# A change to a kernel

A Trainium2 kernel in Tile. Each change is traced through the code before it is run; then its result is given, and at the end why.

## The inputs

From the reference program:

~~~python
D_MODEL = 1024
BATCH = 1
SEQ = 1024
DEPTH = 1
GRID_W = 64
CTX_LEN = 256
CHUNK = 64
NORM_EPS = 1e-6
F_TINY = 1e-30
DN_HEADS = 4
DN_DK = 128
DN_DV = 128
DN_QK = DN_HEADS * DN_DK
DN_V = DN_HEADS * DN_DV
CONV_K = 3
HG_HEADS = 4
HG_DK = 128
HG_DV = 128
HG_K = HG_HEADS * HG_DK
HG_V = HG_HEADS * HG_DV
N_GROUPS = 4
EXPERTS_PER_GROUP = 8
N_EXPERTS = N_GROUPS * EXPERTS_PER_GROUP
TOP_K_IN_GROUP = 2
D_EXPERT = D_MODEL // 2
MOE_BLOCK = 128
IN_SIZES = (2 * DN_QK + DN_V, DN_V, 2 * DN_HEADS, 2 * DN_HEADS, HG_K, 2 * HG_K, HG_V, HG_V, 2 * D_MODEL)
IN_SPLITS = tuple(sum(IN_SIZES[:i + 1]) for i in range(len(IN_SIZES) - 1))
N_IN = sum(IN_SIZES)
kernel_name = 'hybrid_deltanet_hgrn2_hmoe_dit'
F32 = jnp.float32
~~~

The reference program's inputs, by name, type and shape:

~~~text
x: float32 [1, 1024, 1024]
c: float32 [1, 1024]
ctx: float32 [1, 256, 1024]
c_ctx: float32 [1024]
w_ada: float32 [1, 1024, 6144]
b_ada: float32 [1, 6144]
g_mix: float32 [1, 1024]
g_ffn: float32 [1, 1024]
g_final: float32 [1024]
w_in: float32 [1, 1024, 6672]
dn_conv: float32 [1, 3, 1536]
dn_a_log: float32 [1, 2, 4]
dn_dt_bias: float32 [1, 2, 4]
dn_norm_g: float32 [1, 128]
hg_lb_logits: float32 [1, 512]
hg_norm_g: float32 [1, 128]
w_br_dn: float32 [1, 512, 1024]
w_br_hg: float32 [1, 512, 1024]
w_out: float32 [1, 1024, 1024]
w_router_grp: float32 [1, 1024, 4]
b_router_grp: float32 [1, 4]
w_router_exp: float32 [1, 1024, 32]
b_router_exp: float32 [1, 32]
w_exp_gate: float32 [1, 32, 1024, 512]
w_exp_up: float32 [1, 32, 1024, 512]
w_exp_down: float32 [1, 32, 512, 1024]
~~~

## The kernel

This version passes the check below. Parts that the changes do not touch are left out, as marked.

~~~python
import math
from contextlib import ExitStack
import numpy as np
import concourse.bass as bass
import concourse.tile as tile
from concourse import mybir
from concourse.masks import make_identity
from concourse._compat import with_exitstack
F32 = mybir.dt.float32
F32R = mybir.dt.float32r
I32 = mybir.dt.int32
U32 = mybir.dt.uint32
AF = mybir.ActivationFunctionType
ALU = mybir.AluOpType
PSUM = bass.MemoryType.PSUM
DRAM = bass.MemoryType.DRAM
P = 128
D = 1024
KT = 8
NC = 256
NL = 1024
NT = NC + NL
NE = 32
H = 4
EPS = 1e-6
F_TINY = 1e-30
C_Q, C_K, C_V, C_Z, C_BA = 0, 512, 1024, 1536, 2048
C_HQ, C_HF, C_HI, C_HG, C_GD, C_GH = 2064, 2576, 3600, 4112, 4624, 5648
# ... lines 29 to 34 left out
        same = p // 64 == q // 64
# ... lines 36 to 56 left out
    at, arr, n = {}, [], 0
    for key, m in parts.items():
        m = np.broadcast_to(np.asarray(m, np.float32), (P, m.shape[1]))
        at[key] = (n, m.shape[1])
# ... lines 61 to 63 left out
MASK_AT, MASKS = _masks()
@with_exitstack
def trunk_kernel(ctx, tc, x, c, ctxt, c_ctx, w_ada, b_ada, g_mix, g_ffn, g_final, w_in, dn_conv,
# ... lines 67 to 70 left out
    def mm(o, l, r, st=True, sp=True, **kw):
        return nc.tensor.matmul(o, l, r, start=st, stop=sp, **kw)
    def act(o, i, f, **kw):
        return nc.scalar.activation(o, i, f, **kw)
    def tt(e, o, a, b, op):
        return e.tensor_tensor(o, a, b, op=op)
    V, G, S = nc.vector, nc.gpsimd, nc.scalar
    LOG_EXP, EXP_TANH = "natural_log_exp_and_others", "exp_and_others"
    def rsqrt(y, x, t):
        act(y, x, AF.Ln)
        act(y, y, AF.Exp, scale=-0.5)
        V.scalar_tensor_tensor(t, y, -0.5, y, op0=ALU.mult, op1=ALU.mult)
        tt(V, t, t, x, ALU.mult)
        V.scalar_tensor_tensor(y, t, 1.5, y, op0=ALU.add, op1=ALU.mult)
    def rsqrt_few(y, x):
        tt(G, y, x, mhalf[:, :x.shape[1]], ALU.pow)
    def table(name):
        tc.keep_in_program_order(S.preload_act_table_set(name))
    def pool(stack, name, bufs=1, side="left"):
        return stack.enter_context(tc.tile_pool(name=name, bufs=bufs, side=side, reuse_waits="tile"))
    cst = pool(ctx, "cst")
    ps = ctx.enter_context(tc.tile_pool(name="ps", bufs=6, space=PSUM))
    psp = ctx.enter_context(tc.tile_pool(name="psp", bufs=2, space=PSUM))
    dram = ctx.enter_context(tc.tile_pool(name="dram", bufs=1, space=DRAM))
    def bank(name, shape=None):
        t = ps.tile([P, 512], F32, tag="ps", name=name)
        return t
    HALF = [slice(0, 64), slice(64, 128)]
    QUAD = [slice(32 * r, 32 * r + 32) for r in range(4)]
    ident = cst.tile([P, P], F32, name="ident")
    make_identity(nc, ident)
    ones = cst.tile([P, P], F32, name="ones")
    V.memset(ones, 1.0)
    mhalf = cst.tile([P, H], F32, name="mhalf")
    V.memset(mhalf, -0.5)
    NM2 = 6 * P
    mk = cst.tile([P, MASKS.shape[1] - NM2], F32, name="mk")
    def bm(name, d):
        a, n = MASK_AT[name, d]
        return mk[:, a - NM2:a - NM2 + n]
    modT = cst.tile([P, 48, 2], F32, name="modT")
# ... lines 112 to 115 left out
    hT = [(hl.tile([P, KT, NL], F32R, name="hl%d" % i), hc.tile([P, KT, NC], F32R, name="hc%d" % i)) for i in range(2)]
    def h_at(i, k, s0, n):
        return hT[i][1][:, k, s0:s0 + n] if s0 < NC else hT[i][0][:, k, s0 - NC:s0 - NC + n]
    winv = w_in[0].rearrange("(k p) f -> p k f", p=P)
    def load_w(view, c0, n, nk=KT):
        raw = wp.tile([P, KT, P], F32, name="wraw", bufs=2)
        nc.sync.dma_start(raw[:, :nk, :n], view[:, :, c0:c0 + n])
        hi = wp.tile([P, KT, P], F32R, name="whi")
        act(hi[:, :nk, :n], raw[:, :nk, :n], AF.Copy)
        lo = wp.tile([P, KT, P], F32R, name="wlo")
        tt(V, lo[:, :nk, :n], raw[:, :nk, :n], hi[:, :nk, :n].bitcast(F32), ALU.subtract)
        return hi, lo
    G1 = cst.tile([P, KT, 2], F32, name="G1")
    wv = w_ada[0].rearrange("(k p) f -> p k f", p=P)
    with tc.tile_pool(name="pa", bufs=2, reuse_waits="tile") as pa:
        cr = pa.tile([16, P], F32, name="cr", bufs=1)
        nc.sync.dma_start(cr[0:8, :], c[0].rearrange("(r p) -> r p", p=P))
        nc.sync.dma_start(cr[8:16, :], c_ctx.rearrange("(r p) -> r p", p=P))
        def load_rows():
            rows = pa.tile([P, P], F32, name="rows", bufs=1)
            nc.sync.dma_start(rows[0:48, :], b_ada[0].rearrange("(r p) -> r p", p=P))
            nc.sync.dma_start(rows[48:56, :], g_mix[0].rearrange("(r p) -> r p", p=P))
            nc.sync.dma_start(rows[56:64, :], g_ffn[0].rearrange("(r p) -> r p", p=P))
            for t in range(3):
                nc.sync.dma_start(rows[64 + 12 * t:76 + 12 * t, :], dn_conv[0, t].rearrange("(r p) -> r p", p=P))
            nc.sync.dma_start(rows[100:104, :], hg_lb_logits[0].rearrange("(r p) -> r p", p=P))
            nc.sync.dma_start(rows[104:105, :], dn_norm_g)
            nc.sync.dma_start(rows[105:106, :], hg_norm_g)
            return rows
        xin, wada = [], {}
        first_w = []
        def load_x(n):
            for t in range(len(xin), len(xin) + n):
                xin.append(pa.tile([P, D], F32, name="xt", bufs=6))
                nc.sync.dma_start(xin[t], ctxt[0][t * P:(t + 1) * P, :] if t < 2 else x[0][(t - 2) * P:(t - 1) * P, :])
        def load_ada(q):
            wada[q] = pa.tile([P, KT, 256], F32, name="wada", bufs=3)
            nc.sync.dma_start(wada[q], wv[:, :, q * 256:(q + 1) * 256])
        load_x(6)
        load_ada(4)
        rows = load_rows()
        sil = pa.tile([P, KT, 32], F32, name="sil", bufs=1)
# ... lines 158 to 162 left out
        silc = cst.tile([P, KT], F32, name="silc")
        V.tensor_copy(silc, sil[:, :, 0])
        fold = pa.tile([P, 2], F32, name="fold", bufs=1)
        V.tensor_reduce(fold, ident.rearrange("p (j a) -> p a j", a=32)[:, 0:2], axis=mybir.AxisListType.X, op=ALU.add)
        rs = cst.tile([P, 2, 10], F32, name="rs")
        xn = pa.tile([P, KT, NT], F32, name="xn", bufs=1)
        junk = hT[0][1].rearrange("p k n -> p (k n)")
        for t in range(10):
# ... lines 171 to 178 left out
            dg = pa.tile([P, P], F32, name="dg")
# ... lines 180 to 192 left out
        cols = cst.tile([P, 106], F32, name="cols")
# ... lines 194 to 225 left out
    lb = cst.tile([P, H], F32, name="lb")
    oml = cst.tile([P, H], F32, name="oml")
# ... lines 228 to 235 left out
    def hv(t):
        return t.rearrange("p (h f) -> p h f", h=H)
    def bc(ap, n):
        return ap.unsqueeze(2).to_broadcast([ap.shape[0], ap.shape[1], n])
    def bh(ap, n=H):
        return ap.unsqueeze(1).to_broadcast([P, n, ap.shape[1]])
    def pair_of(t, d):
        return t if d == 0 else (1 - t if t < 2 else 11 - t)
    def scr(name, shape):
        return dram.tile(shape, F32, name=name)
# ... lines 246 to 265 left out
    FULL = [(0, 256), (256, 512), (768, 512)]
    LAT = FULL[1:]
    def proj_parts(w, n, groups, evac):
        hi, lo = w
        for s0, N in groups:
            pt = psp.tile([P, 512], F32, name="pj")
# ... lines 272 to 280 left out
    def stream(chunks):
        w = load_w(winv, chunks[0][0], P)
        for i, (c0, f) in enumerate(chunks):
            nxt = load_w(winv, chunks[i + 1][0], P) if i + 1 < len(chunks) else None
            yield from f(w)
            w = nxt
    def woven(work, count, fill, total):
        done = n = 0
        for _ in work:
            n += 1
            while done < total * n // count:
                next(fill, None)
                done += 1
        while done < total:
            next(fill, None)
            done += 1
        return n
    def to_tm(pool, src, dst, h, bufs=1, scale=None, name="tm"):
        tm = pool.tile([P, 10, P], F32, name=name, bufs=bufs)
        for g0, n in ((0, 4), (4, 4), (8, 2)):
            pt = bank("ptm")
            for j in range(n):
                a = (g0 + j) * P
                nc.tensor.transpose(pt[:, j * P:(j + 1) * P], src(a), ident)
                yield
            pv = pt[:, :n * P].rearrange("p (a b) -> p a b", b=P)
            if scale is None:
                V.tensor_copy(tm[:, g0:g0 + n, :], pv)
            else:
                tt(V, tm[:, g0:g0 + n, :], pv, bc(scale[:, g0:g0 + n], P), ALU.mult)
        nc.sync.dma_start(dst[:, h * P:(h + 1) * P].rearrange("(t p) f -> p t f", p=P), tm)
    zr = wk.tile([P, 1283], F32, name="cb")[:, :1280]
    G.memset(zr, 0.0)
# ... lines 314 to 316 left out
    def dn_chunk(kind, h):
# ... lines 318 to 320 left out
        cb = wk.tile([P, 1283], F32, name="cb")
        for z in (0, 257, 1282):
            G.memset(cb[:, z:z + 1], 0.0)
        def pos(s0):
            return 1 + s0 if s0 < NC else 2 + s0
# ... lines 326 to 328 left out
        def post():
            a = 258 if lat_only else 1
            cv = wk.tile([P, 1283], F32, name="cv")
# ... lines 332 to 336 left out
            if kind < 2:
                act(cb[:, a:1282], o, AF.Square)
                dst = d_kq[1 - kind]
                if kind == 1:
                    nc.scalar.dma_start(dst[:, h, 0:NC], cv[:, 1:1 + NC])
                nc.scalar.dma_start(dst[:, h, NC:NT], cv[:, 258:1282])
            yield
            if kind < 2:
# ... lines 345 to 349 left out
                for j in range(lat_only, 4):
                    N = FOURTHS[j][1]
# ... lines 352 to 360 left out
    gsc = cst.tile([P, 2, 8], F32, name="gsc")
# ... lines 362 to 364 left out
    bet = cst.tile([P, 10, 8], F32, name="bet")
    gg = cst.tile([P, 10, 8], F32, name="gg")
    eg = cst.tile([P, 10, 8], F32, name="eg")
    er = cst.tile([P, 10, 8], F32, name="er")
    egl = cst.tile([P, 10, 2, 8], F32, name="egl")
    rkq = cst.tile([P, 2, 10, H], F32, name="rkq")
    rk, rq = rkq[:, 0], rkq[:, 1]
    rki = cst.tile([P, 10, H], F32, name="rki")
    rq2 = cst.tile([P, 10, H], F32, name="rq2")
    br = cst.tile([P, 10, 8], F32, name="br")
    br2 = cst.tile([P, 10, 8], F32, name="br2")
    def gates():
        raw = wp.tile([P, KT, P], F32, name="wraw", bufs=2)
        nc.sync.dma_start(raw[:, :, :16], winv[:, :, C_BA:C_BA + 16])
        both = wp.tile([P, KT, P], F32R, name="whi")
        act(both[:, :, 0:16], raw[:, :, :16], AF.Copy)
        tt(V, both[:, :, 16:32], raw[:, :, :16], both[:, :, 0:16].bitcast(F32), ALU.subtract)
        bq = wk.tile([32, NT], F32, name="row", bufs=1)
        for s0, N in FULL:
            pt = psp.tile([P, 512], F32, name="pj")
# ... lines 385 to 391 left out
        pv = wk.tile([P, 10, 16], F32, name="cat", bufs=1)
        V.tensor_copy(pv, pb[:, :, 0:16])
        tt(V, pv, pv, pb[:, :, 16:32], ALU.add)
        aa = wk.tile([P, 10, 8], F32, name="aa", bufs=1)
        ab = wk.tile([P, 10, 8], F32, name="ab", bufs=1)
        tt(V, aa, pv[:, :, 8:16], gsc[:, 1, :].unsqueeze(1).to_broadcast([P, 10, 8]), ALU.add)
        V.tensor_scalar(bet, pv[:, :, 0:8], -80.0, None, op0=ALU.max)
        act(bet, bet, AF.Exp, scale=-1.0)
        act(ab, aa, AF.Abs)
        act(ab, ab, AF.Exp, scale=-1.0)
        V.tensor_scalar(bet, bet, 1.0, None, op0=ALU.add)
        V.reciprocal(bet, bet)
        act(ab, ab, AF.Ln, bias=1.0)
        V.scalar_tensor_tensor(aa, aa, 0.0, ab, op0=ALU.max, op1=ALU.add)
        V.scalar_tensor_tensor(gg, aa, -1.0, gsc[:, 0, :].unsqueeze(1).to_broadcast([P, 10, 8]),
                               op0=ALU.mult, op1=ALU.mult)
        m2 = wk.tile([P, NM2], F32, name="m2", bufs=1)
        nc.sync.dma_start(m2, masks[:, :NM2])
        def b2(name, d):
            a, n = MASK_AT[name, d]
            return m2[:, a:a + n]
# ... lines 413 to 423 left out
    def norms():
        sk = wk.tile([P, 2, 10, H], F32, name="sk", bufs=1)
# ... lines 426 to 432 left out
        V.tensor_scalar(sk, sk, EPS, None, op0=ALU.add)
        act(rkq, sk, AF.Ln)
        act(rkq, rkq, AF.Exp, scale=-0.5)
        t_ = wk.tile([P, 2, 10, H], F32, name="skt", bufs=1)
        V.scalar_tensor_tensor(t_, rkq, -0.5, rkq, op0=ALU.mult, op1=ALU.mult)
        tt(V, t_, t_, sk, ALU.mult)
        V.scalar_tensor_tensor(rkq, t_, 1.5, rkq, op0=ALU.add, op1=ALU.mult)
# ... lines 440 to 448 left out
        rw = wk.tile([32, NT], F32, name="row", bufs=1)[:16, :]
        cat = wk.tile([P, 10, 16], F32, name="cat", bufs=1)
# ... lines 451 to 459 left out
    def dn_gram(p):
        lat = p >= 2
        tk = slice(p * P, (p + 1) * P)
        kq = s1.tile([P, H, 2, P], F32, name="kq", bufs=1)
# ... lines 464 to 472 left out
        for d in range(2):
            h4 = slice(d * 4, d * 4 + 4)
            i = d * 10 + pair_of(p, d)
            gm = s1.tile([P, H, 64], F32, name="gm")
# ... lines 477 to 482 left out
            dt = s1.tile([P, H, 64], F32, name="dt")
            act(dt.rearrange("p h i -> p (h i)"), pd[:, :256], AF.Exp)
            nb = s1.tile([P, H, 64], F32, name="nb")
            tt(G, nb, bh(bm("nst", d)), bc(br2[:, p, h4], 64), ALU.mult)
            an = s1.tile([P, H, 64], F32, name="an")
# ... lines 488 to 491 left out
            if lat:
                lr = s1.tile([P, H, 64], F32, name="lr")
                tt(G, lr, bh(bm("le", d)), bc(rk[:, p, :], 64), ALU.mult)
                att = s1.tile([P, H, 64], F32, name="att")
# ... lines 496 to 498 left out
    def dn_solve(d, t0, n):
        M = sv.tile([P, 16, 16], F32, name="sm", bufs=2)
        if n < 4:
            G.memset(M, 0.0)
        rows_ = slice(d * 10 + t0, d * 10 + t0 + n)
        src = d_an[rows_].rearrange("t c h (b r) (e i) -> b e (t c h) r i", b=4, e=4)
        for b_ in range(4):
            nc.sync.dma_start(M[32 * b_:32 * b_ + 8 * n], src[b_, b_])
        yield
        T = sv.tile([P, 16, 16], F32, name="sT", bufs=2)
        V.memset(T, 0.0)
        V.memset(T.rearrange("p a b -> p (a b)")[:, 0:256:17], 1.0)
        for k in range(1, 16):
            j = 15 - k if d == 0 else k
            o = slice(j + 1, 16) if d == 0 else slice(0, j)
            pr = sv.tile([P, 15, 15], F32, name="sp")
            tt(V, pr[:, :k, :k], T[:, o, o].rearrange("p i c -> p c i"),
               M[:, j, o].unsqueeze(1).to_broadcast([P, k, k]), ALU.mult)
            V.tensor_reduce(T[:, j, o], pr[:, :k, :k], axis=mybir.AxisListType.X, op=ALU.add)
        TT = sv.tile([P, 16, 16], F32, name="sTT")
        V.tensor_copy(TT, T.rearrange("p a b -> p b a"))
        yield
        dst = d_xy[rows_].rearrange("t c h x (b r) i -> b x (t c h) r i", b=4)
        for b_ in range(4):
            o = slice(16 * (b_ % 2), 16 * (b_ % 2) + 16)
            for x_, t_ in enumerate((TT, T)):
                (nc.scalar if x_ else nc.sync).dma_start(dst[b_, x_, :, :, o], t_[32 * b_:32 * b_ + 8 * n])
        yield
    CB = 3
    def dn_prep(t, d, out_):
# ... lines 529 to 534 left out
        an = dn.tile([P, H, 64], F32, name="an2")
        xy = dn.tile([P, H, 2, 32], F32, name="xy")
# ... lines 537 to 540 left out
        kt = dn.tile([P, H, P], F32, name="kt")
        nc.sync.dma_start(kt, hv(d_kt[tk, :]))
        vt = dn.tile([P, H, P], F32, name="vt", bufs=1)
        nc.sync.dma_start(vt, hv(d_vt[tk, :]))
        bb = dn.tile([P, H, P], F32, name="bb", bufs=1)
        nc.sync.dma_start(bb, d_row[d * 8:d * 8 + 4, tk].unsqueeze(0).to_broadcast([P, H, P]))
        wq = dn.tile([P, H, 2, P], F32, name="wq", bufs=CB)
        if lat:
            x["att"] = dn.tile([P, H, 64], F32, name="att2", bufs=CB)
            nc.sync.dma_start(x["att"], d_att[i].rearrange("p (h i) -> p h i", h=H))
            eb = dn.tile([P, H, P], F32, name="eb", bufs=1)
            nc.sync.dma_start(eb, d_row[d * 8 + 4:d * 8 + 8, tk].unsqueeze(0).to_broadcast([P, H, P]))
            qf = dn.tile([P, H, P], F32, name="qf", bufs=1)
# ... lines 554 to 556 left out
        bl = dn.tile([P, H, 64], F32, name="bl")
# ... lines 558 to 565 left out
        q1 = dn.tile([P, H, 32], F32, name="q1")
# ... lines 567 to 577 left out
        x11 = dn.tile([P, H, 32], F32, name="x11")
# ... lines 579 to 588 left out
        q2 = dn.tile([P, H, 32], F32, name="q2")
# ... lines 590 to 598 left out
        x["ke"] = dn.tile([P, H, P], F32, name="ke", bufs=CB)
# ... lines 600 to 610 left out
        x["u"] = dn.tile([P, H, P], F32, name="u", bufs=CB)
# ... lines 612 to 615 left out
        x["wq"] = wq
        out_.append(x)
        yield
    def dn_step(x, cc):
# ... lines 620 to 622 left out
        u = x["u"]
        if s is not None:
            pw = bank("pws")
            for h in range(H):
                if x["lat"]:
                    mm(hv(pw)[:, h, :], x["wq"][:, h, cc, :], s[:, h, :], h == 0, False, skip_group_check=True)
                else:
                    mm(hv(pw)[cs, h, :], x["wq"][:, h, cc, cs], s[:, h, :])
# ... lines 631 to 635 left out
        sn = dn.tile([P, H, P], F32, name="s%d" % d)
# ... lines 637 to 641 left out
        if x["lat"]:
            for h in range(H):
                mm(hv(pw)[qs, h, :], x["att"][cs, h, :], u[cs, h, :], False, h == H - 1, skip_group_check=True)
            o = dn.tile([P, 512], F32, name="o")
            act(o[qs], pw[qs, :], AF.Copy)
# ... lines 647 to 650 left out
    def cm(t, s0):
        if s0 < NC:
            return t[:, s0:NC]
        r0 = (s0 - NC) // 64
        return t[:, NC:].rearrange("p (c r) -> p r c", r=16)[:, r0:r0 + 8, :]
    def rm(pt, s0):
        return pt if s0 < NC else pt.rearrange("p (r c) -> p r c", c=64)
    def hg_f_chunk(d, h):
        def f(w):
            sg = hk.tile([P, NT], F32, name="sg", bufs=1)
            kk = hk.tile([P, 10, P], F32, name="kk").rearrange("p a b -> p (a b)")
            def evac(pt, s0, N):
                act(cm(sg, s0), rm(pt, s0), AF.Sigmoid)
                act(cm(kk, s0), rm(pt, s0), AF.Sigmoid, scale=-1.0)
            yield from proj_parts(w, P, FULL, evac)
            V.tensor_scalar(sg, sg, oml[:, h:h + 1], lb[:, h:h + 1], op0=ALU.mult, op1=ALU.add)
            V.tensor_scalar(sg, sg, F_TINY, None, op0=ALU.max)
            V.tensor_scalar(kk, kk, oml[:, h:h + 1], None, op0=ALU.mult)
            nc.sync.dma_start(d_hf[d, :, h, :], sg)
            nc.sync.dma_start(d_hk[d, :, h, :], kk)
        return C_HF + d * 512 + h * P, f
    def hg_q_chunk(h):
        def f(w):
            kk = hk.tile([P, 10, P], F32, name="kk").rearrange("p a b -> p (a b)")
            yield from proj_parts(w, P, LAT, lambda pt, s0, N: act(cm(kk, s0), rm(pt, s0), AF.Silu))
            nc.scalar.dma_start(d_hq[:, h, NC:NT], kk[:, NC:])
        return C_HQ + h * P, f
    def hg_v_chunk(h):
        def f(w):
            kk = hk.tile([P, 10, P], F32, name="kk").rearrange("p a b -> p (a b)")
            yield from proj_parts(w, P, FULL, lambda pt, s0, N: act(cm(kk, s0), rm(pt, s0), AF.Copy))
            yield from to_tm(hk, lambda t: kk[:, t:t + P], d_hv, h, 2, name="kk")
        return C_HI + h * P, f
    def gate_chunk(c0, silu, dst):
        def evac(pt, s0, N):
            t = gt.tile([P, 512], F32, name="gev")
            act(t, pt, AF.Tanh, scale=0.5)
            if silu:
                V.scalar_tensor_tensor(t, t, 1.0, pt, op0=ALU.add, op1=ALU.mult)
            (nc.sync if silu else nc.scalar).dma_start(dst[:, s0 - NC:s0 - NC + N], t)
        return c0, lambda w: proj_parts(w, P, LAT, evac)
    def ada2(f0):
        raw = am.tile([P, KT, P], F32, name="araw")
        nc.sync.dma_start(raw, wv[:, :, f0 * P:(f0 + 1) * P])
        tt(G, raw, raw, bc(silc, P), ALU.mult)
        acc = am.tile([P, P], F32, name="acc")
        V.tensor_reduce(acc, raw.rearrange("p k f -> p f k"), axis=mybir.AxisListType.X, op=ALU.add)
        pm = bank("pma")
        mm(pm[:, 0:1], acc, ones[:, 0:1])
        tt(V, modT[:, f0, 0:1], pm[:, 0:1], cols[:, f0:f0 + 1], ALU.add)
    def hg_prep(t, d, out_):
# ... lines 702 to 706 left out
        def fl(t_):
            return t_.rearrange("p h f -> p (h f)")
        f = hg.tile([P, H, P], F32, name="f")
        nc.sync.dma_start(f, d_hf[d, :, :, tk])
        ke = hg.tile([P, H, P], F32, name="k")
        nc.sync.dma_start(ke, d_hk[d, :, :, tk])
        if lat:
            q = hg.tile([P, H, P], F32, name="q")
            nc.sync.dma_start(q, d_hq[:, :, tk])
            qe = hg.tile([P, H, P], F32, name="qe")
            tt(G, qe, q, f, ALU.mult)
            x["qe"] = qe
            att = hg.tile([P, H, 64], F32, name="att2")
            x["att"] = aw[d]
        x["v"] = hg.tile([P, H, P], F32, name="v")
        nc.sync.dma_start(x["v"], hv(d_hv[tk, :]))
        tots = hg.tile([P, 512], F32, name="tots")
        tot, o = fl(f), 0
        def half(t_, a, b):
            return fl(t_).rearrange("p (n a i) -> p n a i", a=2, i=b)[:, :, a, :]
# ... lines 727 to 762 left out
        x["kt"] = hg.tile([P, H, P], F32, name="kt2")
        S.copy(fl(x["kt"]), pt)
        out_.append(x)
        yield
    def hg_step(xs):
        lat = xs[0]["lat"]
        ss = [st.get(("h", d)) for d in range(2)]
        if lat:
            for x in xs:
                x["po"] = bank("po")
                for h in range(H):
                    mm(hv(x["po"])[:, h, :], x["att"][:, h, :], x["v"][:, h, :], h == 0, False, skip_group_check=True)
        yield
        if lat:
            for x, s in zip(xs, ss):
                for h in range(H):
                    mm(hv(x["po"])[:, h, :], x["qe"][:, h, :], s[:, h, :], False, h == H - 1, skip_group_check=True)
        yield
        psus = [bank("psu") for x in xs]
        for x, psu in zip(xs, psus):
            for h in range(H):
                mm(hv(psu)[:, h, :], x["kt"][:, h, :], x["v"][:, h, :])
        for d, (x, s, psu) in enumerate(zip(xs, ss, psus)):
            sn = hg.tile([P, H, P], F32, name="hs%d" % d)
# ... lines 787 to 792 left out
            if lat:
                o = hg.tile([P, 512], F32, name="ho")
                act(o, x["po"], AF.Copy)
                c0 = (x["p"] - 2) * 8
                nc.scalar.dma_start(d_o[1, d].rearrange("(r c) f -> c r f", c=64)[c0:c0 + 8], o)
            yield
    FOURTHS = [(0, 2 * P), (NC, 3 * P), (NC + 3 * P, 3 * P), (NC + 6 * P, 2 * P)]
    pick = wk.tile([P, 8, 32], F32, name="pick", bufs=1)
    V.memset(pick, 0.0)
    V.memset(pick.rearrange("p a b -> p (a b)")[:, 0:256:33], 1.0)
    sums = wk.tile([P, 3 * P], F32, name="sums", bufs=1)
    V.memset(sums, 0.0)
    am_stack = ctx.enter_context(ExitStack())
    am = pool(am_stack, "am", 3)
    todo, first, post = [], [], iter(())
    for kind, h in [(kind, h) for kind in (1, 0, 2) for h in range(H)]:
        parts, count, after = dn_chunk(kind, h)
        for i, _ in enumerate(parts):
            if i == 0 or i > count // 2:
                next(post, None)
        for _ in post:
            pass
        post = after
        next(post)
        if (kind, h) == (1, 0):
            gates()
        if (kind, h) == (2, 0):
            am_stack.close()
            norms()
            s1 = pool(wk_stack, "s1", 2)
            todo = [lambda p=p: dn_gram(p) for p in (0, 1, 2, 3, 9, 8, 4, 5, 6, 7)]
            first = [dn_solve(d, 0, 4) for d in range(2)]
            todo[6:6] = [lambda: [next(g) for g in first]]
            todo[8:8] = [lambda: [next(g) for g in first]]
            todo[10:10] = [lambda: [next(g) for g in first]]
        if kind == 2:
            for _ in range(4 if h == 3 else 3):
                todo.pop(0)()
    for _ in post:
        pass
    wk_stack.close()
    dn_stack = ctx.enter_context(ExitStack())
    dn = pool(dn_stack, "dn", 2)
    yd = [[dn.tile([P, H, 64], F32, name="y%d%d" % (d, k), bufs=1) for k in range(2)] for d in range(2)]
# ... lines 837 to 841 left out
    FILL = 48 * H + 72 * 3 * H
    units = [(t, d) for t in range(10) for d in range(2)]
    def in_turn(*gens):
        gens = list(gens)
        while gens:
            for g in list(gens):
                if next(g, gens) is gens:
                    gens.remove(g)
                else:
                    yield
    def steps(x, d):
        for cc in range(2):
            yield from dn_step(x, cc if d == 0 else 1 - cc)
# ... lines 855 to 857 left out
        for _ in dn_prep(*u, ready):
            pass
    for i, (t, d) in enumerate(units):
        work = [steps(ready.pop(0), d)]
        if i + 2 < len(units):
            work.append(dn_prep(*units[i + 2], ready))
        for j in ((0, 1), (0,), (0, 1), (1, 2, 3), (2,), (2, 3), (3,))[i] if i < 7 else ():
            next(rest[j])
        woven(in_turn(*work), 10 if len(work) == 2 else 4, fill, FILL * (i + 1) // 20 - FILL * i // 20)
    for _ in fill:
        pass
    dn_stack.close()
    sv_stack.close()
    hk_stack.close()
    c_stack.close()
    def o_tile(b, t):
        ts_ = slice(t * P, (t + 1) * P)
        zt = od.tile([P, H, P], F32, name="zt")
        nc.sync.dma_start(zt, d_z[:, 4 * b:4 * b + 4, ts_])
        o = od.tile([P, 2, 512], F32, name="ot")
        nc.sync.dma_start(o, d_o[b, :, ts_, :].rearrange("a t f -> t a f"))
        o0 = o[:, 0, :]
        tt(G, o0, o0, o[:, 1, :], ALU.add)
        sq = o[:, 1, :]
        act(sq, o0, AF.Square)
        ms = od.tile([P, 3, H], F32, name="ms")
        V.tensor_reduce(ms[:, 0], hv(sq), axis=mybir.AxisListType.X, op=ALU.add)
        if b == 0:
            tt(V, ms[:, 0], ms[:, 0], rq2[:, 2 + t, :], ALU.mult)
# ... lines 887 to 891 left out
        def turn():
            pt = bank("pt")
            for h in range(H):
                nc.tensor.transpose(pt[:, h * P:(h + 1) * P], o0[:, h * P:(h + 1) * P], ident)
            V.scalar_tensor_tensor(hv(sq), hv(pt), cols[:, 104 + b:105 + b], zt, op0=ALU.mult, op1=ALU.mult)
            act(oT[b][:, 0, :, ts_], hv(sq), AF.Copy)
            tt(V, oT[b][:, 1, :, ts_], hv(sq), oT[b][:, 0, :, ts_].bitcast(F32), ALU.subtract)
        return turn
    lg = pool(ctx, "lg").tile([P, 8, 36], F32, name="lg")
    rt = pool(ctx, "rt")
    big_a = pool(ctx, "big_a")
    oT = [big_a.tile([P, 2, H, NL], F32R, name="big_a"), None]
    table(EXP_TANH)
    hg_stack = ctx.enter_context(ExitStack())
    od = pool(hg_stack, "od", 2)
    gt = pool(hg_stack, "gt", 2)
    hg = pool(hg_stack, "hg", 2)
    fill = [gate_chunk((C_Z if j < 4 else C_HG) + j % 4 * P, True, d_z[:, j, :]) for j in range(8)]
    fill += [gate_chunk(C_GD + j * P, False, d_g[:, j, :]) for j in range(16)]
    fill = stream(fill)
    nx = [hg.tile([P, H, P], F32, name="nx%d" % d, bufs=1) for d in range(2)]
    aw = [hg.tile([P, H, P], F32, name="aw%d" % d, bufs=1) for d in range(2)]
    for t in nx + aw:
        G.memset(t, 0.0)
    def hg_tile(t):
        xs = []
        preps = [hg_prep(t, d, xs) for d in range(2)]
        while sum(next(g, preps) is not preps for g in preps):
            yield
        yield from hg_step(xs)
        if t >= 2:
            turn = o_tile(0, t - 2)
            yield
            yield
            turn()
            yield
# ... lines 928 to 932 left out
    for _ in fill:
        pass
    hg_stack.close()
    def load_br(i, raw, hi, lo):
        b, m = divmod(i, 8)
        nc.sync.dma_start(raw, (w_br_dn, w_br_hg)[b][0].rearrange("(k p) f -> p k f", p=P)[:, :, m * P:m * P + P])
        act(hi, raw, AF.Copy)
        tt(V, lo, raw, hi.bitcast(F32), ALU.subtract)
        return hi, lo
    wos = [load_br(i, wp.tile([P, KT, P], F32, name="wraw", bufs=2)[:, :H], wp.tile([P, KT, P], F32R, name="whi")[:, :H],
                   wp.tile([P, KT, P], F32R, name="wlo")[:, :H]) for i in range(2)]
    l_stack.close()
    w_stack.close()
    table(LOG_EXP)
    d_row2 = scr("d_row2", [32, P])
    d_xn = scr("d_xn", [NL, D])
    d_y = scr("d_y", [NL, D])
    d_base = scr("d_base", [P, 1])
    big_b = pool(ctx, "big_b")
    oT[1] = big_b.tile([P, 2, H, NL], F32R, name="big_b")
    m_stack = ctx.enter_context(ExitStack())
    h_stack = ctx.enter_context(ExitStack())
    mc = [pool(h_stack, "mc0", 1, "right"), pool(m_stack, "mc1")]
    mb = pool(m_stack, "mb")
    wo_ = pool(m_stack, "wo", 2)
    mod2b = mb.tile([P, D], F32, name="mod2b")
    g2b = mb.tile([P, D], F32, name="g2b")
    mod3b = mb.tile([P, D], F32, name="mod3b")
    mgh = [mc[g].tile([P, KT, 512], F32R, name="mgh") for g in range(2)]
    mrows = mc[1].tile([P, 512], F32, name="part", bufs=8)[:32, :P]
    mcat = mb.tile([P, 32], F32, name="mcat")
# ... lines 964 to 975 left out
    wr = mb.tile([P, KT, 36], F32, name="wr")
    nc.scalar.dma_start(wr[:, :, 0:4], w_router_grp[0].rearrange("(k p) f -> p k f", p=P))
    nc.scalar.dma_start(wr[:, :, 4:36], w_router_exp[0].rearrange("(k p) f -> p k f", p=P))
    brt = mb.tile([P, 36], F32, name="brt")
    nc.scalar.dma_start(brt[:, 0:4], b_router_grp.to_broadcast([P, 4]))
    nc.scalar.dma_start(brt[:, 4:36], b_router_exp.to_broadcast([P, 32]))
    part = [[mc[g].tile([P, 512], F32, name="part", bufs=8) for g in range(2)] for m in range(8)]
    mgl = [[], []]
    def logit_parts():
        pm = bank("pmw")
        for k in range(KT):
            mm(pm[:, :36], modT[:, 24 + k, 0:1].to_broadcast([P, P]), wr[:, k, :], k == 0, k == KT - 1)
        tt(V, brt, brt, pm[:, :36], ALU.add)
        tt(V, wr, wr, mcat[:, 16:24].unsqueeze(2).to_broadcast([P, KT, 36]), ALU.mult)
    a_stack = ctx.enter_context(ExitStack())
    ma = pool(a_stack, "ma", 2)
    o_stack = ctx.enter_context(ExitStack())
    od = pool(o_stack, "od2", 3)
    turn_at = {3: 0, 5: 1, 7: 2, 8: 3, 10: 4, 11: 5, 13: 6, 14: 7}
    turns = [o_tile(1, t) for t in range(3)]
    wo = []
    def part_wo(g, k):
        if k == 0:
            wo.append((big_a, big_b)[g].tile([P, 2, KT, 512], F32R, name=("big_a", "big_b")[g]))
        raw = wo_.tile([P, 2, 512], F32, name="wraw")
        nc.sync.dma_start(raw, wov[:, k:k + 2, g * 512:g * 512 + 512])
        act(wo[g][:, 0, k:k + 2, :], raw, AF.Copy)
        tt(V, wo[g][:, 1, k:k + 2, :], raw, wo[g][:, 0, k:k + 2, :].bitcast(F32), ALU.subtract)
    def low_parts(m, sums):
        for g in range(2):
            mgl[g].append(mc[g].tile([P, 512], F32R, name="part", bufs=8))
            tt(G, mgl[g][m], sums[g], mgh[g][:, m, :].bitcast(F32), ALU.subtract)
    wov = w_out[0].rearrange("(k p) f -> p k f", p=P)
    sums = []
    for i in range(16):
        b, m = divmod(i, 8)
        hi, lo = wos[i]
        if i == 8:
            o_stack.close()
            mt = pool(a_stack, "mt", 4)
        if i < 14:
            wos.append(load_br(i + 2, ma.tile([P, H, P], F32, name="braw"),
                               ma.tile([P, H, P], F32R, name="bhi", bufs=3), ma.tile([P, H, P], F32R, name="blo", bufs=3)))
        for g in range(2):
            gs = slice(g * 512, g * 512 + 512)
            gd = ma.tile([P, 512], F32, name="gd")
# ... lines 1022 to 1028 left out
            if b == 0:
                V.scalar_tensor_tensor(part[m][g], gd, 1.0, pb, op0=ALU.add, op1=ALU.mult)
                t = turn_at.get(2 * m + g)
                if t is not None:
                    turns[t]()
                    if t + 3 < 8:
                        turns.append(o_tile(1, t + 3))
            else:
                tmp = mt.tile([P, 512], F32, name="btmp")
                V.scalar_tensor_tensor(tmp, gd, 1.0, pb, op0=ALU.add, op1=ALU.mult)
                tt(V, tmp, tmp, part[m][g], ALU.add)
                act(mgh[g][:, m, :], tmp, AF.Copy)
                sums.append(tmp)
                if g == 0 and m:
                    low_parts(m - 1, sums[-3:-1])
# ... lines 1044 to 1047 left out
    low_parts(7, sums[-2:])
    a_stack.close()
    mo = pool(m_stack, "mo", 2)
    x1s = mo.tile([P, 4, 512], F32, name="x1s", bufs=1)
    ss = mo.tile([P, 3, 8], F32, name="ss", bufs=1)
    AX = mybir.AxisListType.X
    tok = bm("tok", 0)
    def small(name, shape, dt=F32):
        return rt.tile([P] + shape, dt, name=name)
    def b3(ap, n):
        return ap.unsqueeze(2).to_broadcast([P, ap.shape[1], n])
    place = small("place", [2, 8])
    key = small("key", [2, 8])
# ... lines 1061 to 1065 left out
    tabled = []
    tb = small("tb", [NE])
    tbi = small("tbi", [NE], I32)
    ptab = psp.tile([P, 512], F32, name="pj")
    def choose(a, n):
        ts = slice(a, a + n)
        def tmp(name, shape):
            return mo.tile([P, 4] + shape, F32, name=name, bufs=1)[:, :n]
        def red(name, src, op=ALU.max):
            t = tmp(name, [1])[:, :, 0]
            V.tensor_reduce(t, src, axis=AX, op=op)
            return t
        def one_hot(w, src, mx, m):
            tt(V, w, src, b3(mx, m), ALU.is_equal)
            tt(V, w, w, bm("desc%d" % m, 0).unsqueeze(1).to_broadcast([P, n, m]), ALU.mult)
            tt(V, w, w, b3(red("wm", w), m), ALU.is_equal)
        def g8(t):
            return t.rearrange("p t (g e) -> p t g e", e=8)
        def b8(t):
            return t.unsqueeze(3).to_broadcast([P, n, 4, 8])
# ... lines 1086 to 1098 left out
        oh = mo.tile([P, 2, 4, NE], F32, name="oh", bufs=1)[:, :, :n]
# ... lines 1100 to 1115 left out
        V.tensor_scalar(den, e2, 1.0, None, op0=ALU.add)
# ... lines 1117 to 1119 left out
        wv_ = mo.tile([P, 2, 4, 2, NE], F32, name="wv", bufs=1)[:, :, :n]
# ... lines 1121 to 1127 left out
        pk = mo.tile([P, 2, 4, NE], F32, name="pk", bufs=1)[:, :, :n]
        tt(V, pk, oh, rank.unsqueeze(1).to_broadcast([P, 2, n, NE]), ALU.mult)
        V.tensor_reduce(place[:, :, ts], pk, axis=AX, op=ALU.add)
        rr = wo_.tile([P, KT, P], F32, name="wraw").rearrange("p (k t) f -> p k t f", k=2)[:, :, :n]
        for k in range(2):
# ... lines 1133 to 1139 left out
        tt(G, pk, oh, bm("e1024", 0).unsqueeze(1).unsqueeze(1).to_broadcast([P, 2, n, NE]), ALU.mult)
        V.tensor_reduce(key[:, :, ts], pk, axis=AX, op=ALU.add)
        tt(G, key[:, :, ts], key[:, :, ts], place[:, :, ts], ALU.add)
        if a + n == 8:
            V.tensor_scalar(tbi, ptab[:, 0:NE], 2048.0, None, op0=ALU.add)
            tabled.append(V.tensor_copy(tb, ptab[:, NE:2 * NE]))
    routes = []
    for q, (g, t) in enumerate([(g, t) for h, g in ((0, 0), (0, 1), (1, 1), (1, 0)) for t in range(4 * h, 4 * h + 4)]):
# ... lines 1148 to 1153 left out
        xr = mo.tile([P, 512], F32, name="xr", bufs=3)
        nc.sync.dma_start(xr, x[0][ts_, gs])
        po = bank("pout")
        i = 0
        for a_, j, k in [(a_, j, k) for ks in (range(KT - 1), (KT - 1,)) for a_, j in ((0, 0), (0, 1), (1, 0)) for k in ks]:
            mm(po, (mgh[t // 4][:, k, tc_], mgl[t // 4][k][:, tc_])[a_], wo[g][:, j, k, :], i == 0, i == 23)
            i += 1
            if i == 14 and routes:
                next(routes[-1])
        if routes:
            next(routes[-1])
        if q == 8:
            pick = choose(0, 4)
        if 8 <= q <= 12:
            next(pick, None)
        x1 = xr if last else x1s[:, t % 4, :]
        tt(V, po, po, mod2b[:, gs], ALU.mult)
        tt(V, x1, po, xr, ALU.add)
        nc.sync.dma_start(d_y[ts_, gs], x1)
        act(bank("sq"), x1, AF.Square, accum_out=ss[:, g, t:t + 1])
        if last:
            xt = mo.tile([P, D], F32, name="xt")
            sr = ss[:, 2, t:t + 1]
            tt(V, sr, ss[:, 0, t:t + 1], ss[:, 1, t:t + 1], ALU.add)
            V.tensor_scalar(sr, sr, 1.0 / D, EPS, op0=ALU.mult, op1=ALU.add)
            rsqrt_few(sr, sr)
            for j in range(2):
                js = slice(j * 512, j * 512 + 512)
                V.scalar_tensor_tensor(xt[:, js], x1 if j == g else x1s[:, t % 4, :], sr, g2b[:, js],
                                       op0=ALU.mult, op1=ALU.mult)
                tt(G, xt[:, js], xt[:, js], mod3b[:, js], ALU.add)
            nc.sync.dma_start(d_xn[ts_, :], xt)
        def route(g=g, t=t, x1=x1, last=last):
            h2 = mo.tile([P, 4, P], F32, name="h2")
# ... lines 1188 to 1193 left out
            for q in range(4):
                mm(pl[:, :36], h2[:, q, :], wr[:, 4 * g + q, :], q == 0, q == 3)
            if not last:
                S.copy(lg[:, t, :], pl[:, :36])
            else:
                tt(V, lg[:, t, :], lg[:, t, :], pl[:, :36], ALU.add)
                V.scalar_tensor_tensor(lg[:, t, :], lg[:, t, :], ss[:, 2, t:t + 1], brt, op0=ALU.mult, op1=ALU.add)
            yield
        routes.append(route())
        if q == 7:
            h_stack.close()
            spare = pool(h_stack, "more0", 1, "right")
            more = spare.tile([P, 4, 2048], F32, name="more0")
        if q == 11:
            more_b = big_b.tile([P, 4, 2048], F32, name="big_b")
    more_a = big_a.tile([P, 4, 2048], F32, name="big_a")
    pick = choose(4, 3)
    next(pick, None)
    next(routes[-1])
    next(routes[-1])
    rest = choose(7, 1)
    next(pick, None)
    next(rest)
    next(pick, None)
    for _ in rest:
        pass
    m_stack.close()
    more_r = pool(ctx, "raws").tile([P, 4, 2048], F32, name="raws")
    slots = [m[:, i] for m in (more, more_b, more_a, more_r) for i in range(4)]
    fc = pool(ctx, "fc")
    mod5b = fc.tile([P, D], F32, name="mod5b")
    nc.scalar.dma_start(mod5b.rearrange("p (k f) -> p k f", f=P),
                        d_row2[24:32, :].unsqueeze(0).to_broadcast([P, KT, P]))
    def late(name, shape):
        return fc.tile([P] + shape, F32, name=name)
# ... lines 1229 to 1231 left out
    ob = late("ob", [NE])
    V.tensor_reduce(ob, cmp_, axis=AX, op=ALU.add)
    inc = late("inc", [NE])
    V.tensor_tensor_scan(inc, ones[:, :NE], ob, 0.0, op0=ALU.mult, op1=ALU.add)
    pcol_ = bm("tok", 0)[:, 0:1]
    le = late("le", [NE])
    V.tensor_scalar(le, inc, pcol_, None, op0=ALU.is_le)
    ov = late("ov", [3])
    V.tensor_reduce(ov[:, 0:1], le, axis=AX, op=ALU.add)
    tt(V, le, le, ob, ALU.mult)
    V.tensor_reduce(ov[:, 1:2], le, axis=AX, op=ALU.add)
    V.tensor_scalar(ov[:, 0:1], ov[:, 0:1], float(NE - 1), None, op0=ALU.min)
    tt(V, ov[:, 2:3], pcol_, ov[:, 1:2], ALU.subtract)
# ... lines 1245 to 1248 left out
    ovi = fc.tile([1, 2, P], I32, name="ovi")
    for i in range(2):
        po_ = bank("pov")
        nc.tensor.transpose(po_[:1, :P], ov[:, i:i + 1], ident)
        V.tensor_copy(ovi[:, i, :], po_[:1, :P])
    me_stack = ctx.enter_context(ExitStack())
    me = pool(me_stack, "me", 2)
    def row_tile(pool_, i):
        t = pool_.tile([P, D], F32, name="xg%d" % i, bufs=1)
        G.memset(t, 0.0)
        return t
    xgs = [row_tile(me, i) for i in range(2)]
    n_raw = [0]
    def split(raw_src):
        i = n_raw[0]
        n_raw[0] += 1
        raw = slots[i if i < 16 else 4 + (i - 16) % 8]
        if i == 12:
            G.tensor_copy(raw[:, 0:1], tb[:, 0:1])
        nc.sync.dma_start(raw.rearrange("p (k f) -> p k f", f=raw_src.shape[-1]), raw_src)
        for a in (slice(0, 1024), slice(1024, 2048)):
            hi = me.tile([P, 1024], F32R, name="ehi", bufs=4)
            act(hi, raw[:, a], AF.Copy)
            lo = me.tile([P, 1024], F32R, name="elo", bufs=4)
            tt(V, lo, raw[:, a], hi.bitcast(F32), ALU.subtract)
            yield hi, lo
    def tr_split(src, n, name):
        pool_ = me if n == KT else lp
        th = pool_.tile([P, n, P], F32R, name=name + "h", bufs=n // 4)
        tl = pool_.tile([P, n, P], F32R, name=name + "l", bufs=n // 4)
        for g in range(n // 4):
            pt = bank("pt")
            for j in range(4):
                k = 4 * g + j
                nc.tensor.transpose(pt[:, j * P:(j + 1) * P], src[:, k * P:(k + 1) * P], ident)
            sl = slice(4 * g, 4 * g + 4)
            act(th[:, sl, :].rearrange("p a b -> p (a b)"), pt, AF.Copy)
            tt(V, tl[:, sl, :].rearrange("p a b -> p (a b)"), pt,
               th[:, sl, :].bitcast(F32).rearrange("p a b -> p (a b)"), ALU.subtract)
        return th, tl
    def expert(xg, wg, wu, wd, gather, gate, scatter):
        xg = xgs[xg]
        gather(xg)
        yield
        xh, xl = tr_split(xg, KT, "x")
        pgu = []
        for j, w in enumerate((wg, wu)):
            pg = bank("pg")
            pgu.append(pg)
            i = 0
            wv_ = w.rearrange("(k p) f -> p k f", p=P)
            for cc in range(2):
                for half, (hi, lo) in enumerate(split(wv_[:, 4 * cc:4 * cc + 4, :])):
                    for a_, b_ in ((xh, hi), (xl, hi), (xh, lo)):
                        for k in range(2):
                            mm(pg, a_[:, 4 * cc + 2 * half + k, :], b_[:, k * 512:(k + 1) * 512], i == 0, i == 23)
                            i += 1
                if j == 0:
                    yield
        yield
        hh = lp.tile([P, 512], F32, name="hh", bufs=1)
        act(hh, pgu[0], AF.Silu)
        tt(V, hh, hh, pgu[1], ALU.mult)
        th, tl = tr_split(hh, 4, "t")
        yo = lp.tile([P, D], F32, name="yo", bufs=3)
        po = [psp.tile([P, 512], F32, name="pj") for _ in range(2)]
        wv_ = wd.rearrange("(k p) f -> p k f", p=P)
        n = [0, 0]
        for cc in range(2):
            for k, (hi, lo) in enumerate(split(wv_[:, 2 * cc:2 * cc + 2, :])):
                for a_, b_ in ((th, hi), (tl, hi), (th, lo)):
                    for g in range(2):
                        mm(po[g], a_[:, 2 * cc + k, :], b_[:, g * 512:g * 512 + 512], n[g] == 0, n[g] == 11)
                        n[g] += 1
        yield
        for g in range(2):
            gs = slice(g * 512, g * 512 + 512)
            act(yo[:, gs], po[g], AF.Copy, scale=gate)
            tt(G, yo[:, gs], yo[:, gs], mod5b[:, gs], ALU.mult)
        scatter(yo)
        yield
    def gather_by(idx):
        return lambda xg: nc.gpsimd.indirect_dma_start(
            out=xg, out_offset=None, in_=d_xn[:, :], in_offset=bass.IndirectOffsetOnAxis(ap=idx, axis=0),
            bounds_check=NL - 1, oob_is_err=False)
    def scatter_by(idx):
        return lambda yo: nc.gpsimd.indirect_dma_start(
            out=d_y[:, :], out_offset=bass.IndirectOffsetOnAxis(ap=idx, axis=0), in_=yo, in_offset=None,
            bounds_check=NL - 1, oob_is_err=False, compute_op=ALU.add)
    def routed(e):
        return expert(e % 3, w_exp_gate[0, e], w_exp_up[0, e], w_exp_down[0, e],
               gather_by(tbi[:, e:e + 1]), tb[:, e:e + 1], scatter_by(tbi[:, e:e + 1]))
    runs = [routed(e) for e in range(NE)]
    with tc.issue_after(tabled[0].ins):
        for i in range(2):
            next(runs[i])
        for _ in range(3):
            next(runs[0])
    h_stack.close()
    lp = pool(h_stack, "lp", 1, "right")
    xgs.append(row_tile(lp, 2))
    gfb = lp.tile([P, D], F32, name="gfb")
    nc.scalar.dma_start(gfb, g_final.unsqueeze(0).to_broadcast([P, D]))
    next(runs[2])
    for e in range(NE):
        if e + 3 < NE:
            next(runs[e + 3])
        order = (e + 1, e, e + 1, e, e + 1)
        for i in order:
            if i < NE:
                next(runs[i])
    nb_ = nc.values_load(ovi[0:1, 1, 0:1], min_val=0, max_val=16)
    with tc.For_i(0, nb_, 1) as i:
        ei = nc.sync.value_load(ovi[0:1, 0, bass.ds(i, 1)], min_val=0, max_val=NE - 1)
        base = me.tile([P, 1], F32, name="base")
        nc.sync.dma_start(base, d_base[bass.ds(i, 1)].to_broadcast([P, 1]))
        kb = me.tile([P, 16], F32, name="kb")
        V.tensor_scalar(kb, key.rearrange("p k t -> p (k t)"), base, None, op0=ALU.subtract)
        pt = bank("ptov")
        for j in range(4):
            rr = lp.tile([P, 4, P], F32, name="rr", bufs=1)
# ... lines 1370 to 1373 left out
        to = me.tile([P, 1], F32, name="to")
        V.tensor_copy(to, pt[:, 1:2])
        toi = me.tile([P, 1], I32, name="toi")
        V.tensor_scalar(toi, pt[:, 0:1], 2048.0, None, op0=ALU.add)
        def at(w):
            return w[0][bass.ds(ei, 1)].rearrange("a k f -> (a k) f")
        for _ in expert(0, at(w_exp_gate), at(w_exp_up), at(w_exp_down),
                        gather_by(toi), to, scatter_by(toi)):
            pass
    me_stack.close()
    fp = pool(ctx, "fp", 8)
    xs = []
    for t in range(8):
        xs.append(fp.tile([P, D], F32, name="fx"))
        nc.sync.dma_start(xs[t], d_y[t * P:(t + 1) * P, :])
    for t in range(8):
        sr = fp.tile([P, 1], F32, name="fs")
        sq = fp.tile([P, D], F32, name="fq", bufs=2)
        act(sq, xs[t], AF.Square, accum_out=sr)
        V.tensor_scalar(sr, sr, 1.0 / D, EPS, op0=ALU.mult, op1=ALU.add)
        rsqrt_few(sr, sr)
        V.scalar_tensor_tensor(xs[t], xs[t], sr, gfb, op0=ALU.mult, op1=ALU.mult)
        nc.sync.dma_start(out[0][t * P:(t + 1) * P, :], xs[t])
_INS = ['x', 'c', 'ctx', 'c_ctx', 'w_ada', 'b_ada', 'g_mix', 'g_ffn', 'g_final', 'w_in', 'dn_conv',
        'dn_a_log', 'dn_dt_bias', 'dn_norm_g', 'hg_lb_logits', 'hg_norm_g', 'w_br_dn', 'w_br_hg', 'w_out',
        'w_router_grp', 'b_router_grp', 'w_router_exp', 'b_router_exp', 'w_exp_gate', 'w_exp_up', 'w_exp_down', 'masks']
_OUTS = [((1, 1024, 1024), 'float32')]
def kernel(**inputs):
    import concourse.bacc as _bacc
    import concourse.tile as _tile
    from concourse import mybir as _mybir
    from concourse.bass_utils import run_bass_kernel_spmd as _run
    nc = _bacc.Bacc("TRN2", target_bir_lowering=False, num_devices=1)
    arrays, args = {}, []
    for name in _INS:
        a = MASKS if name == "masks" else np.ascontiguousarray(inputs[name])
        arrays[f"in_{name}_dram"] = a
        args.append(nc.dram_tensor(f"in_{name}_dram", a.shape, _mybir.dt.from_np(a.dtype), kind="ExternalInput").ap())
    for i, (shape, dtype) in enumerate(_OUTS):
        dt = _mybir.dt.from_np(np.dtype(dtype))
        args.append(nc.dram_tensor(f"out_{i}_dram", shape, dt, kind="ExternalOutput").ap())
# ... lines 1415 to 1419 left out
~~~

## The check

Each version is built for the chip and then run in the instruction-level simulator with its race detector on. The run must end, and the outputs must be finite and agree with the reference within bounds. A version can fail by a data race, a semaphore race, a deadlock, NaN or inf, wrong values, a read of memory that it has not written, or a refusal by the build. The simulator fills memory that was never written with NaN and refuses most reads of bytes that still belong to an earlier tile. Tile gives a tile its slot at its first write; tiles of one tag take their slots in the order in which the code first writes them, while other ready work may be reordered; a deadlock over slots is found when the kernel is built. The race detector takes semaphore waits and drains, with what follows from them, as order. Queue order serves between TensorE's matmuls and transposes, except in the row-tile case below; on another engine it does not order a compute instruction's write after an earlier compute instruction's read, whatever the distance. It also counts as data races, when nothing orders them, two engines on one PSUM bank and 32-partition quadrant, reads included; two matmuls from different row tiles of one tiling mode into one bank and quadrant; and two Pool instructions in which different Q7 cores both read or both write the same 16 partitions, the cores being counted from each operand's start partition. A wait on an engine's compute instruction covers its earlier compute instructions. Most reads of SBUF or PSUM bytes last written under another tensor's name are refused, padding included.

## Change 1, to the kernel above

~~~diff
--- before.py
+++ after.py
@@ -1258,11 +1258,15 @@
         G.memset(t, 0.0)
         return t
     xgs = [row_tile(me, i) for i in range(2)]
+    order_ = list(range(16))
+    for i in range(16, 6 * NE + 6):
+        order_.append(order_[i - max(8, 12 - (i - 16) // 10)])
+    unused = [i for i in range(4, 16) if i not in order_[6 * NE - 24:]]
     n_raw = [0]
     def split(raw_src):
         i = n_raw[0]
         n_raw[0] += 1
-        raw = slots[i if i < 16 else 4 + (i - 16) % 8]
+        raw = slots[order_[i]]
         if i == 12:
             G.tensor_copy(raw[:, 0:1], tb[:, 0:1])
         nc.sync.dma_start(raw.rearrange("p (k f) -> p k f", f=raw_src.shape[-1]), raw_src)
@@ -1327,17 +1331,23 @@
             tt(G, yo[:, gs], yo[:, gs], mod5b[:, gs], ALU.mult)
         scatter(yo)
         yield
-    def gather_by(idx):
+    def gather_by(idx, rows=d_xn):
         return lambda xg: nc.gpsimd.indirect_dma_start(
-            out=xg, out_offset=None, in_=d_xn[:, :], in_offset=bass.IndirectOffsetOnAxis(ap=idx, axis=0),
+            out=xg, out_offset=None, in_=rows[:, :], in_offset=bass.IndirectOffsetOnAxis(ap=idx, axis=0),
             bounds_check=NL - 1, oob_is_err=False)
     def scatter_by(idx):
         return lambda yo: nc.gpsimd.indirect_dma_start(
             out=d_y[:, :], out_offset=bass.IndirectOffsetOnAxis(ap=idx, axis=0), in_=yo, in_offset=None,
             bounds_check=NL - 1, oob_is_err=False, compute_op=ALU.add)
+    def last_rows(yo):
+        tt(V, xgs[0], xgs[0], yo, ALU.add)
+        normed(xgs[0], xgs[0], sr[:, 8:9])
+        nc.gpsimd.indirect_dma_start(
+            out=out[0], out_offset=bass.IndirectOffsetOnAxis(ap=tbi[:, NE - 1:NE], axis=0), in_=xgs[0], in_offset=None,
+            bounds_check=NL - 1, oob_is_err=False)
     def routed(e):
         return expert(e % 3, w_exp_gate[0, e], w_exp_up[0, e], w_exp_down[0, e],
-               gather_by(tbi[:, e:e + 1]), tb[:, e:e + 1], scatter_by(tbi[:, e:e + 1]))
+               gather_by(tbi[:, e:e + 1]), tb[:, e:e + 1], scatter_by(tbi[:, e:e + 1]) if e < NE - 1 else last_rows)
     runs = [routed(e) for e in range(NE)]
     with tc.issue_after(tabled[0].ins):
         for i in range(2):
@@ -1353,10 +1363,10 @@
     for e in range(NE):
         if e + 3 < NE:
             next(runs[e + 3])
-        order = (e + 1, e, e + 1, e, e + 1)
-        for i in order:
-            if i < NE:
-                next(runs[i])
+        if e == NE - 1:
+            break
+        for i in (e + 1, e, e + 1, e, e + 1) if e < NE - 2 else (e, e):
+            next(runs[i])
     nb_ = nc.values_load(ovi[0:1, 1, 0:1], min_val=0, max_val=16)
     with tc.For_i(0, nb_, 1) as i:
         ei = nc.sync.value_load(ovi[0:1, 0, bass.ds(i, 1)], min_val=0, max_val=NE - 1)
@@ -1380,20 +1390,23 @@
         for _ in expert(0, at(w_exp_gate), at(w_exp_up), at(w_exp_down),
                         gather_by(toi), to, scatter_by(toi)):
             pass
-    me_stack.close()
-    fp = pool(ctx, "fp", 8)
-    xs = []
-    for t in range(8):
-        xs.append(fp.tile([P, D], F32, name="fx"))
-        nc.sync.dma_start(xs[t], d_y[t * P:(t + 1) * P, :])
-    for t in range(8):
-        sr = fp.tile([P, 1], F32, name="fs")
-        sq = fp.tile([P, D], F32, name="fq", bufs=2)
-        act(sq, xs[t], AF.Square, accum_out=sr)
+    def normed(dst, src, sr):
+        act(xgs[2], src, AF.Square, accum_out=sr)
         V.tensor_scalar(sr, sr, 1.0 / D, EPS, op0=ALU.mult, op1=ALU.add)
         rsqrt_few(sr, sr)
-        V.scalar_tensor_tensor(xs[t], xs[t], sr, gfb, op0=ALU.mult, op1=ALU.mult)
+        V.scalar_tensor_tensor(dst, src, sr, gfb, op0=ALU.mult, op1=ALU.mult)
+    xs = [slots[i][:, j:j + D] for i in unused[:4] for j in (0, D)]
+    sr = lp.tile([P, 9], F32, name="sr")
+    for t in range(8):
+        nc.sync.dma_start(xs[t], d_y[t * P:(t + 1) * P, :])
+    for _ in range(4):
+        next(runs[NE - 1])
+    G.memset(xgs[0], 0.0)
+    gather_by(tbi[:, NE - 1:NE], d_y)(xgs[0])
+    for t in range(8):
+        normed(xs[t], xs[t], sr[:, t:t + 1])
         nc.sync.dma_start(out[0][t * P:(t + 1) * P, :], xs[t])
+    next(runs[NE - 1])
 _INS = ['x', 'c', 'ctx', 'c_ctx', 'w_ada', 'b_ada', 'g_mix', 'g_ffn', 'g_final', 'w_in', 'dn_conv',
         'dn_a_log', 'dn_dt_bias', 'dn_norm_g', 'hg_lb_logits', 'hg_norm_g', 'w_br_dn', 'w_br_hg', 'w_out',
         'w_router_grp', 'b_router_grp', 'w_router_exp', 'b_router_exp', 'w_exp_gate', 'w_exp_up', 'w_exp_down', 'masks']
~~~

### Trace

1. Hunks in order.
 - Slot choice: `raw = slots[order_[i]]` replaces the fixed rotation. `unused` lists slots outside the late window.
 - `gather_by(idx, rows=d_xn)` gains a source. `last_rows` adds `yo` into `xgs[0]`, norms it and scatters into `out[0]`. Expert 31 gets `last_rows` instead of a scatter-add.
 - The main loop stops short for expert 31.
 - The tail drops pool `fp` and keeps `me` open. `xs` become halves of `slots`, `sr` is a [P, 9] tile in `lp`, and `xgs[2]` takes the squares.

2. Slot table. For i = 16..25 the lag is 12, giving 4..13. At i = 26 the lag is 11, so `order_[26]` = `order_[15]` = 15, then 27..35 give 4..12. For 36..45 (lag 10) the values are 15, 4..12. For 46..55 (lag 9) they are 4..12, 4. From 56 on the lag is 8: 6, 7, 8, 9, 10, 11, 12, 4, repeating. Slots 0..3 never return after i = 3, which matters because `more0` is freed by `h_stack.close()`. The prelude runs four splits (two gate, two up), as before.

3. Are there enough unused slots? `order_[168:]` holds {4, 6..12}, so `unused` = [5, 13, 14, 15]. Four slots of 2048 floats cut at 0 and 1024 give eight [P, 1024] views, matching eight values of t. All belong to `more_b` or `more_r`, whose pools are still open. DMAs fill each view before `normed` reads it, under the same tensor name.

4. Is the index bounded? Experts 0..30 use 186 splits, the traced loop body takes 186..191, and expert 31 takes 192..197. `order_` has 16 + 182 = 198 entries. Expert 31's slots lie in {4, 6..12}, apart from the `xs` slots. Inside the runtime loop the slot numbers are fixed at trace time, so every trip reuses the same six, and Tile orders the reuse.

5. Generator counts. `expert` yields after the gather, after each of the two gate chunks, after the up projection, after the down projection and after the scatter: six. Expert 0: one, three in the prelude, two at e = 0. Expert 15: one at e = 12, three at e = 14, two at e = 15. Expert 30: one at e = 27, three at e = 29, then `(e, e)` at e = 30. Expert 31: one at e = 28, none at e = 30, `break` at 31, four after the loop, one last. Six each, so no StopIteration and no lost work.

6. Does `xgs[1]` keep expert 31's rows across the loop? 31 % 3 = 1. Experts 29 and 30 use `xgs[2]` and `xgs[0]`, and the loop calls `expert(0, ...)`. Nothing writes `xgs[1]` after the gather. Expert 28's transposes of it were traced in iteration 27, ahead of that gather. The rows survive.

7. Values. The final `d_y` rows lack only expert 31's main block. The gather from `d_y` follows every scatter-add in program order, and `d_y` is a Tile DRAM tile, so read-after-write is ordered. Adding `yo` gives the full residual row, which is normed and overwrites the incomplete `out` row. Overflow tokens of expert 31 went into `d_y` through the loop. Rows with an index near 2048 are skipped by `bounds_check=NL - 1`. There `xgs[0]` is 0 from the memset plus `yo`, computed from memset or earlier rows, so it is initialised, and its scatter is skipped too. Token rows within one expert do not repeat if the routing table is a table of distinct tokens; `choose` is partly left out, but this change leaves it alone.

8. Names. `normed`, `sr` and `xs` are bound in the enclosing function before the last `next` calls `last_rows`. The earlier `sr = ss[:, 2, ...]` is rebound by `lp.tile`. `rows=d_xn` is bound at definition, after `d_xn` exists. Each `sr` column is written by `accum_out` before its read, and column 8 is only for `last_rows`.

9. Operands. `rsqrt_few` is a Pool op on a [P, 1] SBUF column, as before. `scalar_tensor_tensor` with `dst` equal to `src` overlaps exactly, element by element, as the removed tail did. Neither new operand is in PSUM. The scatter into `out[0]` is a plain copy of [P, 1024] rows on the Pool queue from offset 0, same dtype, no compute op.

10. `xgs[2]` as junk: expert 29 (29 % 3 = 2) was its last user and has finished. The ACT squares only write it, and nobody reads it afterwards. For `xgs[0]`, loop reads, memset, gather, add, square, scale and scatter are all accesses to a Tile tile; the Pool queue alone would not order a DMA behind the memset, but Tile emits those waits.

11. Space. `lp` holds `xg2` 4096, `gfb` 4096, `hh` 2048, `th` and `tl` 4096, `yo` 12288 and `rr` 2048: 28672 bytes, plus 36 for `sr`, in the region where `more0` had 32768. Lines 1370 to 1373 are left out and unchanged. The `fp` pool is gone. `me` now closes with `ctx`, before `fc` on the left; `lp` is on the right.

12. PSUM. Expert 31 opens its `pg` and `pj` banks only after the loop. The two `pj` banks wait for the last `next`, while the tail in between takes no bank. No slot cycle appears.

13. Are the two writes of `out` ordered? `nc.sync.dma_start(out[0][t * P...], xs[t])` is followed by the Pool scatter into `out[0]`. No data operand of the scatter waits for those stores, and the Trainium skill's DMA page says issue order gives no completion order. The order therefore needs Tile's write-after-write tracking on a kernel argument that is not a pool tile. Tile is described as tracking RAW, WAR and WAW and supplying all semaphores, and the scatter is traced last against an access pattern covering all of `out[0]`. That supports an edge, though the printed lines do not show it for an external tensor.

14. Weighing. Slots, counts, values, space and names close. The riskiest access is the scatter to `out[0]` after the eight row stores, closed by Tile's dependency on the same tensor with `last_rows` traced after them. If that edge were missing, the failure would be a data race. The forecast is a pass.

Verdict before the run: it passes the check (chance of passing: 77 in 100).

### Result

The version passed the check.

## Why change 1 passed

A near version deadlocked:

~~~text
DeadlockException: Deadlock detected!
Tile ptov_19121 (needed by I-19096, BassTileLoopBlock from kernel.py::1369) is waiting for a slot of tag 'ps' of pool 'ps' (bufs=6); only 2 of that tag's slots are held (by po_19038, po_19039), but this control-flow block can't start until as many are free as its body uses.
If the tiles on a line above must be live at the same time, raise bufs= for their tag or give some of them another tag.
  line 1424, in kernel: with _tile.TileContext(nc) as tc:
~~~

From that version to this one:

~~~diff
--- before.py
+++ after.py
@@ -1291,5 +1291,5 @@
                th[:, sl, :].bitcast(F32).rearrange("p a b -> p (a b)"), ALU.subtract)
         return th, tl
-    def expert(xg, wg, wu, wd, gather, gate, scatter, late_=False):
+    def expert(xg, wg, wu, wd, gather, gate, scatter):
         xg = xgs[xg]
         gather(xg)
@@ -1316,5 +1316,5 @@
         th, tl = tr_split(hh, 4, "t")
         yo = lp.tile([P, D], F32, name="yo", bufs=3)
-        po = [bank("po") if late_ else psp.tile([P, 512], F32, name="pj") for _ in range(2)]
+        po = [psp.tile([P, 512], F32, name="pj") for _ in range(2)]
         wv_ = wd.rearrange("(k p) f -> p k f", p=P)
         n = [0, 0]
@@ -1348,5 +1348,5 @@
     def routed(e):
         return expert(e % 3, w_exp_gate[0, e], w_exp_up[0, e], w_exp_down[0, e],
-               gather_by(tbi[:, e:e + 1]), tb[:, e:e + 1], scatter_by(tbi[:, e:e + 1]) if e < NE - 1 else last_rows, e == NE - 1)
+               gather_by(tbi[:, e:e + 1]), tb[:, e:e + 1], scatter_by(tbi[:, e:e + 1]) if e < NE - 1 else last_rows)
     runs = [routed(e) for e in range(NE)]
     with tc.issue_after(tabled[0].ins):
@@ -1364,5 +1364,7 @@
         if e + 3 < NE:
             next(runs[e + 3])
-        for i in (e + 1, e, e + 1, e, e + 1) if e + 1 < NE else (e,):
+        if e == NE - 1:
+            break
+        for i in (e + 1, e, e + 1, e, e + 1) if e < NE - 2 else (e, e):
             next(runs[i])
     nb_ = nc.values_load(ovi[0:1, 1, 0:1], min_val=0, max_val=16)
@@ -1398,4 +1400,6 @@
     for t in range(8):
         nc.sync.dma_start(xs[t], d_y[t * P:(t + 1) * P, :])
+    for _ in range(4):
+        next(runs[NE - 1])
     G.memset(xgs[0], 0.0)
     gather_by(tbi[:, NE - 1:NE], d_y)(xgs[0])
~~~

The weak place is PSUM held across `with tc.For_i(0, nb_, 1) as i:`. The message gives the rule: the control-flow block cannot start until as many slots of a tag are free as its body uses. The body takes `ps` slots for `ptov`, the transposes and both `pg` tiles, out of bufs=6.

In the near version expert 31 took one `next` at e = 28, three at e = 30 and one at e = 31. That fifth step ends after the down projection, with `po = [bank("po") if late_ else ...]` filled. The reads `act(yo[:, gs], po[g], AF.Copy, scale=gate)` come only in the sixth step, traced after the loop. Two `ps` slots stay held (`po_19038`, `po_19039`), and by the message the 4 left are too few. The block waits for reads that stand behind it.

Here `(e, e)` at e = 30 and `break` at e = 31 leave expert 31 with only its gather before the loop. `for _ in range(4): next(runs[NE - 1])` opens its `pg` and `pj` tiles after it. Changing `po` back to `pj` without moving the steps would likely block too, since the body also takes both `pj` buffers of `psp` (not run). After the loop the two `pj` tiles stay held while the rows are normed, but `normed` takes no bank.

The trace in hindsight. Step 12 decided it: "Expert 31 opens its `pg` and `pj` banks only after the loop", resting on step 5's count of one, four and one. It did not state that the loop block needs all its body's slots free at its start, which is the rule in the message.

The slot table, `unused` = [5, 13, 14, 15], 198 entries, six yields and 28672 bytes all recount correctly.

Step 7 leans on the partly left-out `choose`, and step 11 on lines left out of the loop body. Step 13 inferred an edge between the row stores and the scatter into `out[0]`; the pass shows that the race detector found no unordered pair there. The chip is not run.

To carry over. When generator steps move across a Tile control-flow block, count per tag the PSUM slots whose last read is traced after the block, and check that the rest cover what its body uses.
